# A change to a kernel

A Trainium2 kernel in Tile. Each change is traced through the code before it is run; then its result is given, and at the end why.

## The inputs

From the reference program:

~~~python
D_MODEL = 1024
BATCH = 1
SEQ = 1024
DEPTH = 2
N_MIXERS = 2
N_A_LAYERS = (DEPTH + 1) // 2
N_B_LAYERS = DEPTH // 2
DN_HEADS = 8
DN_HEAD_DIM = 128
DN_KEY = DN_HEADS * DN_HEAD_DIM
DN_VAL = DN_HEADS * DN_HEAD_DIM
DN_QKV = 2 * DN_KEY + DN_VAL
DN_IN = DN_QKV + DN_VAL + 2 * DN_HEADS
DN_CONV = 4
DN_CHUNK = 64
CF_CH = D_MODEL
CF_KERNEL = 31
FF_DIM = 4 * D_MODEL
ALPHA = (2.0 * DEPTH) ** 0.25
BETA_INIT = (8.0 * DEPTH) ** -0.25
N_MOD = 6
LN_EPS = 1e-5
RMS_EPS = 1e-6
L2_EPS = 1e-6
kernel_name = "hybrid_gdn_conformer_deepnorm_adaln"
_drawn_inputs = setup_inputs
def setup_inputs(seed: int = 0) -> dict:
    key = jax.random.key(seed)
    ks = jax.random.split(key, 24)
    nrm = jax.random.normal
    f32 = jnp.float32
    x = nrm(ks[0], (BATCH, SEQ, D_MODEL), f32)
    c = nrm(ks[1], (BATCH, D_MODEL), f32)
    ada_w = nrm(ks[2], (DEPTH, D_MODEL, N_MOD * D_MODEL), f32) * (0.1 * D_MODEL ** -0.5)
    ada_b = nrm(ks[3], (DEPTH, N_MOD * D_MODEL), f32) * 0.01
    ln_g = 1.0 + 0.01 * nrm(ks[4], (DEPTH, 2, D_MODEL), f32)
    ln_b = 0.01 * nrm(ks[5], (DEPTH, 2, D_MODEL), f32)
    dn_w_in = nrm(ks[6], (N_A_LAYERS, D_MODEL, DN_IN), f32) * D_MODEL ** -0.5
    dn_conv_w = nrm(ks[7], (N_A_LAYERS, DN_CONV, DN_QKV), f32) * DN_CONV ** -0.5
    dn_a_log = jnp.log(jax.random.uniform(ks[8], (N_A_LAYERS, DN_HEADS), f32, 1.0, 16.0))
    dt = jnp.exp(jax.random.uniform(ks[9], (N_A_LAYERS, DN_HEADS), f32, float(np.log(1e-3)), float(np.log(1e-1))))
    dn_dt_bias = dt + jnp.log(-jnp.expm1(-dt))
    dn_norm_w = 1.0 + 0.01 * nrm(ks[10], (N_A_LAYERS, DN_HEAD_DIM), f32)
    dn_w_out = nrm(ks[11], (N_A_LAYERS, DN_VAL, D_MODEL), f32) * (BETA_INIT * DN_VAL ** -0.5)
    cf_w_in = nrm(ks[12], (N_B_LAYERS, D_MODEL, 2 * CF_CH), f32) * D_MODEL ** -0.5
    cf_dw_w = nrm(ks[13], (N_B_LAYERS, CF_KERNEL, CF_CH), f32) * CF_KERNEL ** -0.5
    cf_dw_b = 0.01 * nrm(ks[14], (N_B_LAYERS, CF_CH), f32)
    cf_ln_g = 1.0 + 0.01 * nrm(ks[15], (N_B_LAYERS, CF_CH), f32)
    cf_ln_b = 0.01 * nrm(ks[16], (N_B_LAYERS, CF_CH), f32)
    cf_w_out = nrm(ks[17], (N_B_LAYERS, CF_CH, D_MODEL), f32) * (BETA_INIT * CF_CH ** -0.5)
    ff_w1 = nrm(ks[18], (DEPTH, D_MODEL, FF_DIM), f32) * D_MODEL ** -0.5
    ff_w2 = nrm(ks[19], (DEPTH, FF_DIM, D_MODEL), f32) * (BETA_INIT * FF_DIM ** -0.5)
    return {"x": x, "c": c, "ada_w": ada_w, "ada_b": ada_b, "ln_g": ln_g, "ln_b": ln_b,
            "dn_w_in": dn_w_in, "dn_conv_w": dn_conv_w, "dn_a_log": dn_a_log,
            "dn_dt_bias": dn_dt_bias, "dn_norm_w": dn_norm_w, "dn_w_out": dn_w_out,
            "cf_w_in": cf_w_in, "cf_dw_w": cf_dw_w, "cf_dw_b": cf_dw_b, "cf_ln_g": cf_ln_g,
            "cf_ln_b": cf_ln_b, "cf_w_out": cf_w_out, "ff_w1": ff_w1, "ff_w2": ff_w2}
def setup_inputs(seed=0):
    import zlib
    import numpy as np
    out = dict(_drawn_inputs(seed))
    spreads = {}
    factors = {'ada_b': 4.273,
     'ln_g': 2.77,
     'dn_norm_w': 36.327,
     'cf_dw_b': 8.0,
     'cf_ln_g': 64.0,
     'cf_ln_b': 64.0,
     'ln_b': 6.63}
    for name, (base, spread) in spreads.items():
        noise = np.random.default_rng([zlib.crc32(name.encode()), seed]).standard_normal(out[name].shape)
        drawn = base * np.exp(spread * noise) if base else spread * noise
        out[name] = __import__('jax').numpy.asarray(drawn.astype(out[name].dtype))
    for name, factor in factors.items():
        out[name] = (out[name] * factor).astype(out[name].dtype)
    return out
~~~

## The kernel

This version passes the check below. Parts that the changes do not touch are left out, as marked.

~~~python
from contextlib import ExitStack
import numpy as np
import concourse.bass as bass
import concourse.tile as tile
from concourse import mybir
from concourse._compat import with_exitstack
F32 = mybir.dt.float32
F32R = mybir.dt.float32r
AF = mybir.ActivationFunctionType
ALU = mybir.AluOpType
PSUM = bass.MemoryType.PSUM
DRAM = bass.MemoryType.DRAM
P = 128
D = 1024
S = 1024
KT = D // P
HALF = 512
NH = 8
NCH = S // P
NC2 = NCH // 2
CONV = 4
CFK = 31
FF = 4096
ALPHA = 4.0 ** 0.25
LN_EPS = 1e-5
RMS_EPS = 1e-6
L2_EPS = 1e-6
NB = 16
SKEW1 = 7
W_LEAD = (2.2, 0.95, 0.75)
ADA_AT = (-1.0, 0.6)
ADA_DENSE = 14
UP_AT = (0.02, 0.1, 0.2, 0.3)
RES_AT = (0.05,)
CF_AT = (0.02, 0.15, 0.25)
TAP = (0.23, 0.23)
TOK_AT = (0.0, 0.1, 0.15, 0.3)
ROWS_AT = (0.0, 0.1)
BACK_AT = (0.0, 0.12, 0.25, 0.35, 0.45, 0.6)
LN = {'ln00_0': (0.2, 0.6, 3.1, 4.3, 0.35), 'ln00_1': (0.3, 0.6, 3.1, 4.3, 0.35), 'ln01_0': (0.3, 0.6, 3.1, 4.3, 0.35), 'ln01_1': (0.3, 0.6, 3.1, 4.3, 0.35), 'lncf0': (0.1, 0.6, 3.1, 4.3, 0.35), 'lncf1': (0.1, 0.6, 3.1, 4.3, 0.35), 'ln10_0': (0.3, 0.6, 3.1, 4.3, 0.35), 'ln10_1': (0.3, 0.6, 3.1, 4.3, 0.35)}
EACH = ((7, 5, 5, 5, 5, 5, 5, 5), (0, 0, 0, 0, 8, 7, 7, 7))
COVER = (7, 14, 7)
LAST_AT = ((0.3, 0.4, 0.45, 0.6, 1.0, 1.1), (1.1, 1.2, 1.25, 1.4, 1.8, 1.9), (1.9, 2.0, 2.05, 2.2, 2.6, 2.7), (2.7, 2.8, 2.85, 3.0, 3.4, 3.5))
FIN_AT = ((0.1, 0.2, 0.25, 0.4, 0.7, 1.0), (0.25, 0.35, 0.4, 0.55, 0.85, 1.15), (-0.95, -0.85, 0.1, 0.2, 0.5, 0.6), (-0.85, -0.75, 0.2, 0.3, 0.6, 0.7))
W_HI = 0.02
W_LO = 0.37
CONV_AT = (0.02, 0.04, 0.207, 0.29, 0.33)
PREP_AT = (0.0, 0.03, 0.05, 0.12, 0.14, 0.17, 0.22, 0.25, 0.38, 0.41, 0.46, 0.49, 0.52)
DECAY_AT = (0.5, 0.95, 1.04)
SUB_AT = 0.15
INV_AT = (0.05, 0.12, 0.155, 0.2178, 0.2528, 0.3156, 0.3506, 0.4133, 0.4483, 0.5111, 0.5461, 0.6089, 0.6439, 0.7067, 0.7417, 0.8044, 0.8394, 0.9022, 0.9372)
SCAN_AT = (0.0, 0.035, 0.0833, 0.1183, 0.1667, 0.2017, 0.25, 0.285, 0.3333, 0.3683, 0.4167, 0.4517, 0.5, 0.535, 0.5833, 0.6183, 0.6667, 0.7017, 0.75, 0.785, 0.8333, 0.8683, 0.9167, 0.9517)
OUT_AT = (0.04, 0.2, 0.6, 0.63)
Z_AT = 0.03
DNO_AT = 0.03
OG_AT = 4.65
LATE_AT = (19.2, 19.8)
G0_AT = (-0.87, -0.86, -0.85, -0.83, -0.8, 0.85, 0.88, 0.9, 0.95)
FIRST_AT = ((-1.0, -0.96, -0.92, -0.88, -0.84), (-0.88, -0.84, -0.8, -0.76, -0.72), (-0.76, -0.72, -0.68, -0.64, -0.6), (-0.64, -0.6, -0.56, -0.52, -0.48), (-0.52, -0.48, -0.44, -0.4, -0.36), (-0.4, -0.36, -0.32, -0.28, -0.24), (-0.28, -0.24, -0.2, -0.16, -0.12))
W_FIRST = ((-0.8, -0.392, -0.252),)
H0_AT = (0.5, 1.5, 2.3, 2.8, 3.5, 4.5, 5.5, 6.2)
G1_AT = (0.02, 0.05, 0.1, 0.14, 0.2, 0.24, 0.64, 0.7, 0.75, 0.8)
PLAN = {0: (3, 0, ()), 1: (1, 2, ()), 2: (1, 2, ()), 3: (0, 3, ()), 4: (3, 1, ()), 16: (0, 2, ()), 17: (0, 2, (3,)), 18: (0, 0, (6, 0, 4, 7, 1))}
C_ADAB = 0
C_LNG = C_ADAB + 96
C_LNB = C_LNG + 32
C_CONV = C_LNB + 32
C_NORM = C_CONV + 96
C_DW = C_NORM + 1
C_DWB = C_DW + 8 * CFK
C_CG = C_DWB + 8
C_CB = C_CG + 8
NCOLS = C_CB + 8
K_ID = 0
K_TRI = 1
K_STR = 2
K_LOW = 3
NCONST = 4
CONSTW = NCONST * P + NB * NB + 8
_mark = lambda s: None
@with_exitstack
def tile_hybrid(ctx, tc, xT, c, adaT, cols, rows, gates, w_gate, w_first, w_dn, w_dno, w_cf, w_cfo,
                w_1, w_2, consts, out):
    nc = tc.nc
    ve, sc, te, gp = nc.vector, nc.scalar, nc.tensor, nc.gpsimd
    uid = [0]
    def nm(s):
        uid[0] += 1
        return f"{s}_{uid[0]}"
    class Bufs:
        def __init__(self, name, **tags):
            self.stack = ExitStack()
            self.pool, self.tags = self.stack.enter_context(tc.tile_pool(name=name, bufs=1)), tags
        def __call__(self, tag, n=HALF, dt=F32, p=P):
            return self.pool.tile([p, n] if isinstance(n, int) else [p] + n, dt, name=nm(tag), tag=tag,
                                  bufs=self.tags.get(tag, 1))
        def close(self):
            self.stack.close()
    cb = Bufs("const")
    hb = Bufs("act", tz=3, lo=20)
    wb = Bufs("weights", raw=3, whi=2, wlo=2)
    sm = Bufs("small", st=2, mv=2, lnst=2, lnrow=2, rs=2, nb=2, ssk=2, ssq=2, nk=2, br2=6, eq=6, gl=6, ss=3, Rt=2, vt=2)
    dr = ctx.enter_context(tc.tile_pool(name="dr", bufs=1, space=DRAM))
    pstack = ExitStack()
    banks = {}
    def psum_phase(**tags):
        pstack.close()
        banks["pool"] = pstack.enter_context(tc.tile_pool(name=nm("psum"), bufs=1, space=PSUM))
        banks.update(tags)
    def bank(tag):
        return banks["pool"].tile([P, HALF], F32, name=nm(tag), tag=tag, bufs=banks[tag])
    psum_phase(pd=2, pp=2, pi=2, ps=2)
    def blk(j):
        return slice(j * P, (j + 1) * P)
    def half_of(hf):
        return slice(hf * HALF, (hf + 1) * HALF)
    count = {}
    def did(*key):
        count[key] = count.get(key, 0) + 1
    def need(*key, n):
        assert count.get(key, 0) >= n, key
    mod = [[cb(f"mod{l}_{j}", KT) for j in range(6)] for l in range(2)]
    condb = cb("condb", D)
    def raw_tile(ap):
        raw = wb("raw", 1024)
        nc.sync.dma_start(raw, ap)
        return raw
    def ada(l, j, k):
        ada_sum(raw_tile(adaT[l, j * KT + k]), l, j, k)
    def ada_sum(raw, l, j, k):
        did("ada", l, j)
        ve.tensor_tensor_reduce(out=raw, in0=raw, in1=condb, op0=ALU.mult, op1=ALU.add,
                                scale=1.0, scalar=0.0, accum_out=mod[l][j][:, k:k + 1])
        a = C_ADAB + l * 48 + j * KT + k
        m = mod[l][j][:, k:k + 1]
        ve.scalar_tensor_tensor(m, m, 1.0 if j in (1, 2, 4, 5) else 0.0, col[:, a:a + 1], op0=ALU.add, op1=ALU.add)
    ada_left = [(l, j, k) for l, j in ((0, 2), (0, 3), (0, 4), (0, 5), (1, 0), (1, 1), (1, 2), (1, 3), (1, 4), (1, 5))
                for k in range(KT)]
    def ada_some(n):
        for _ in range(min(n, len(ada_left))):
            ada(*ada_left.pop(0))
    def load_w(ap):
        raw = raw_tile(ap)
        hi = wb("whi", 1024, F32R)
        sc.copy(hi, raw)
        lo = wb("wlo", 1024, F32R)
        ve.tensor_tensor(lo, raw, hi.bitcast(F32), op=ALU.subtract)
        return hi, lo
    def mm3(ps, w, off, acts, first=True, last=True):
        n = len(acts)
        for i, (ah, al) in enumerate(acts):
            s_ = slice(off + i * P, off + (i + 1) * P)
            te.matmul(ps, lhsT=w[0][:, s_], rhs=ah, start=(first and i == 0), stop=False)
            te.matmul(ps, lhsT=w[0][:, s_], rhs=al, start=False, stop=False)
            te.matmul(ps, lhsT=w[1][:, s_], rhs=ah, start=False, stop=(last and i == n - 1))
    H = [[None] * KT, [None] * KT]
    AX = [[None] * KT, [None] * KT]
    def ax_tile(k, hf):
        return hb(f"ax{k}_{hf}")
    def lo_of(lo, x32, hi):
        ve.tensor_tensor(lo, x32, hi.bitcast(F32), op=ALU.subtract)
    def put_h(k, hf, hi_op, x32):
        hi, lo = hb(f"hh{k}_{hf}", dt=F32R), hb("lo", dt=F32R)
        hi_op(hi)
        lo_of(lo, x32, hi)
        H[hf][k] = (hi, lo)
    def power(o, i, e):
        gp.tensor_tensor(o, i, expo[e][:, 0:i.shape[1]], op=ALU.pow)
    def resid(ps, k, hf, g):
        ve.scalar_tensor_tensor(AX[hf][k], ps, g[:, k:k + 1], AX[hf][k], op0=ALU.mult, op1=ALU.add)
    def x_again(k, hf):
        AX[hf][k] = ax_tile(k, hf)
        nc.sync.dma_start(AX[hf][k], xT[k][:, half_of(hf)])
        gp.tensor_scalar(AX[hf][k], AX[hf][k], ALPHA, None, op0=ALU.mult)
    def out_tile(w_dram, g, k, hf, per=0):
        w = load_w(w_dram[k])
        ada_some(per)
        ps = bank("pd")
        for j in range(KT):
            mm3(ps, w, j * P, [H[hf][j]], j == 0, j == KT - 1)
            if j < KT - 1:
                yield
        resid(ps, k, hf, g)
        yield
    def run(g):
        for _ in g:
            pass
    def out_proj(w_dram, g, hf, per=0):
        for k in range(KT):
            run(out_tile(w_dram, g, k, hf, per))
    _mark('ada0')
    nc.sync.dma_start(condb, c.broadcast_to([P, D]))
    sc.activation(condb, condb, AF.Silu)
    col = cb("col", NCOLS)
    nc.sync.dma_start(col, cols)
    def h0(k, hf):
        t = hb("tz")
        nc.sync.dma_start(t, xT[k][:, half_of(hf)])
        s_, b_ = mod[0][1][:, k:k + 1], mod[0][0][:, k:k + 1]
        x32 = hb("tz")
        sc.activation(x32, t, AF.Identity, bias=b_, scale=s_)
        put_h(k, hf, lambda hi: sc.activation(hi, t, AF.Identity, bias=b_, scale=s_), x32)
    first = [bank(t) for t in ("pd", "pd", "pp", "pp", "pi", "pi", "ps", "ps")]
    for k in range(KT):
        ada(0, 0, k)
        ada(0, 1, k)
        h0(k, 0)
        w = load_w(w_first[k])
        for n, ps in enumerate(first):
            mm3(ps, w, n * P, [H[0][k]], k == 0, k == KT - 1)
    kcl = cb("kcl", CONSTW)
    nc.sync.dma_start(kcl, consts)
    kc = kcl[:, 0:NCONST * P].rearrange("p (n m) -> p n m", m=P)
    low16 = kc[:, K_LOW, :]
    eye = kcl[:, NCONST * P:NCONST * P + NB * NB]
    blk_mask = kcl[:, NCONST * P + NB * NB:]
    gate_c = cb("gate_c", [2, NH])
    nc.sync.dma_start(gate_c, gates.rearrange("(o a) h -> o a h", o=1).broadcast_to([P, 2, NH]))
    ident = kc[:, K_ID, :]
    ones = cb("ones", 1)
    gp.memset(ones, 1.0)
    expo = {}
    for e in (0.5, -0.5):
        expo[e] = cb(nm("expo"), NC2)
        gp.memset(expo[e], e)
    dp = Bufs("dnp")
    db = Bufs("dn", pre=2, k=4, q=4, v=2, NT=2, A=2, Xc=2, o=2, gb=2)
    VC = [P, NC2, P]
    GS = [P, NH, NC2]
    future = dp("future", P)
    ve.tensor_scalar(future, kc[:, K_TRI, :], -1.0, 1.0e30, op0=ALU.add, op1=ALU.mult)
    nea = dp("nea", NH)
    sc.activation(nea, gate_c[:, 0, :], AF.Exp)
    ve.tensor_scalar(nea, nea, -1.0, None, op0=ALU.mult)
    hist = dp("hist", [24, CONV - 1])
    gp.memset(hist, 0.0)
    states = [dp(f"S{h}", P) for h in range(NH)]
    beta, gam, negam, kdec, gdr = {}, {}, {}, {}, {}
    def v3(t):
        return t.rearrange("p (c m) -> p c m", m=P)
    def bc_col(t2d):
        return t2d.unsqueeze(2).broadcast_to(VC)
    def flat(t):
        return t.rearrange("p h c -> p (h c)")
    def token_gates(hf):
        if hf == 0:
            ps = first[0]
        else:
            ps = yield
        gt = hb("tz")
        sc.copy(gt[0:16, :], ps[0:16, :])
        yield
        gps = bank("pp")
        for j in range(NC2):
            te.transpose(gps[:, j * 16:(j + 1) * 16], gt[0:16, blk(j)], ident[0:16, 0:16])
        yield
        gv = gps[:, 0:64].rearrange("p (c t h) -> p t h c", t=2, h=NH)
        def tile_(name):
            return dp(f"{name}{hf}", [NH, NC2])
        b_, gx, gy, gz, gq, gcol = [tile_(n) for n in ("beta", "gx", "gy", "gz", "gq", "gcol")]
        sc.activation(b_, gv[:, 0], AF.Sigmoid)
# ... lines 262 to 265 left out
        yield
        gp.tensor_scalar(gz, gy, 2.0, None, op0=ALU.add)
        yield
        ve.reciprocal(gz, gz)
# ... lines 270 to 272 left out
        for t_ in range(15, 0, -2):
            gp.tensor_mul(gq, gq, gz)
            gp.tensor_scalar(gq, gq, 2.0 / t_, None, op0=ALU.add)
        gp.tensor_mul(gq, gq, gy)
        gp.tensor_scalar(gx, gx, 0.0, None, op0=ALU.max)
        gp.tensor_add(gq, gq, gx)
        gp.tensor_tensor(gcol, gq, nea.unsqueeze(2).broadcast_to(GS), op=ALU.mult)
        yield
        n = NH * NC2
        ps = bank("pp")
        te.matmul(ps[:, 0:n], lhsT=kc[:, K_TRI, :], rhs=flat(gcol), start=True, stop=True)
        te.matmul(ps[:, n:2 * n], lhsT=kc[:, K_STR, :], rhs=flat(gcol), start=True, stop=True)
        yield
        gm, ng, kd = [tile_(x) for x in ("gam", "negam", "kdec")]
        ve.tensor_copy(flat(gm), ps[:, 0:n])
        sc.activation(flat(kd), ps[:, n:2 * n], AF.Exp)
        sc.activation(ng, gm, AF.Exp)
        yield
        ve.tensor_scalar(ng, ng, -1.0, None, op0=ALU.mult)
        ps = bank("pp")
        te.transpose(ps[0:n, 0:P], flat(gm), ident)
        yield
        grow = dp("grow", P, p=n)
        ve.tensor_copy(grow, ps[0:n, 0:P])
        d = dr.tile([NH, HALF], F32, name=nm("gdr"))
        nc.sync.dma_start(d.rearrange("h (c p) -> (h c) p", p=P), grow)
        beta[hf], gam[hf], negam[hf], kdec[hf], gdr[hf] = b_, gm, ng, kd, d
        yield
    def split_w(ap, d):
        raw = raw_tile(ap)
        yield
        hi = wb("whi", 1024, F32R)
        sc.copy(hi, raw)
        yield
        lo = wb("wlo", 1024, F32R)
        ve.tensor_tensor(lo, raw, hi.bitcast(F32), op=ALU.subtract)
        d["w"] = (hi, lo)
        yield
    def dense_mm(d, hf, v):
        ps = bank("pd")
        for j in range(KT):
            assert count.get(("h", hf, j), 0) == v
            mm3(ps, d["w"], j * P, [H[hf][j]], j == 0, j == KT - 1)
            if j == KT - 1:
                d["ps"] = ps
            yield
    def conv(d, nt, hf, tag, out):
        ps = d["ps"]
        pre = db("pre", HALF + CONV - 1)
        gp.tensor_copy(pre[:, 0:CONV - 1], hist[:, nt, :])
        sc.copy(pre[:, CONV - 1:], ps)
        if hf == 0:
            gp.tensor_copy(hist[:, nt, :], pre[:, HALF:])
        a = db(tag)
        b_ = C_CONV + nt * CONV
        sc.activation(a, ps, AF.Copy, scale=col[:, b_ + 3:b_ + 4])
        yield
        for j in range(3):
            ve.scalar_tensor_tensor(a, pre[:, j:j + HALF], col[:, b_ + j:b_ + j + 1], a,
                                    op0=ALU.mult, op1=ALU.add)
            yield
# ... lines 334 to 336 left out
    def z_out(d, h, hf):
        AX[hf][h] = ax_tile(h, hf)
        sc.activation(AX[hf][h], d["ps"], AF.Silu)
        yield
    def dno_out(d, k, hf):
        need("ada", 0, 2, n=KT)
        resid(d["ps"], k, hf, mod[0][2])
        yield
    def temp(kind, u):
        i = {"V": u % 2, "kd": 2 + u % 3, "E": 5 + u % 3}[kind]
        return hb(f"ax{i}_{1 if u < 10 else 0}")
    def head_decay(u, d):
        hf, h = divmod(u, NH)
        gb = db("gb")
        nc.sync.dma_start(gb, gdr[hf][h:h + 1, :].broadcast_to([P, HALF]))
        yield
        E = temp("E", u)
# ... lines 354 to 359 left out
        gl = d["gl"] = sm("gl", NC2)
# ... lines 361 to 363 left out
    def head_prep(u, d):
        hf, h = divmod(u, NH)
        k = d["k"]
        kd = temp("kd", u)
        ssk, ssq = sm("ssk", NC2), sm("ssq", NC2)
# ... lines 369 to 374 left out
        gp.tensor_scalar(ssk, ssk, L2_EPS, None, op0=ALU.add)
# ... lines 376 to 380 left out
        nk = sm("nk", NC2)
        power(nk, ssk, 0.5)
        br2 = d["br2"] = sm("br2", NC2)
# ... lines 384 to 386 left out
        NT = d["NT"] = db("NT")
# ... lines 388 to 391 left out
        d_in = dr.tile([NC2, pitch], F32, name=nm("d_in"), tag="d_in", bufs=2)
        nc.sync.dma_start(bass.AP(d_in.tensor, d_in.offset, [[P, P], [pitch, NC2], [1, P]]), v3(NT))
        A = d["A"] = db("A", [NB, NB], p=32)
# ... lines 395 to 406 left out
        gp.tensor_scalar(ssq, ssq, L2_EPS, None, op0=ALU.add)
# ... lines 408 to 413 left out
        ve.tensor_tensor(v3(vn), v3(ps), bc_col(nk), op=ALU.mult)
        d["vn"] = vn
        eq = d["eq"] = sm("eq", NC2)
# ... lines 417 to 428 left out
    def head_sub(u, d):
        A, X, T = d["A"], db("X", [NB, NB], p=32), db("T", [NB, NB], p=32)
# ... lines 431 to 437 left out
        d_out = dr.tile([32, NB * NB], F32, name=nm("d_out"), tag="d_out", bufs=2)
        nc.sync.dma_start(d_out, X.rearrange("p a b -> p (a b)"))
        Xc = d["Xc"] = db("Xc", [NC2, NB])
        nc.sync.dma_start(Xc, bass.AP(d_out.tensor, d_out.offset, [[NB, P], [8 * NB * NB, NC2], [1, NB]]))
        yield
    def head_inv(u, d):
        NT = d["NT"]
        V, VT, W = temp("V", u), db("VT"), db("W")
        sh = [P, NC2, 8, NB]
        ve.tensor_tensor(V.rearrange("p (c j b) -> p c j b", c=NC2, j=8), d["Xc"].unsqueeze(2).broadcast_to(sh),
                         blk_mask.unsqueeze(1).unsqueeze(3).broadcast_to(sh), op=ALU.mult)
        yield
        def transposed(n):
            ps = bank("pi")
            for j in range(NC2):
                te.transpose(ps[0:n, j * n:(j + 1) * n], V[0:n, j * P:j * P + n], ident[0:n, 0:n])
            yield
            sc.copy(VT[0:n].rearrange("p (c m) -> p c m", c=NC2)[:, :, 0:n],
                    ps[0:n, 0:NC2 * n].rearrange("p (c m) -> p c m", c=NC2))
            yield
        def at(t, j, r, c, n):
            return t[r:r + n, j * P + c:j * P + c + n]
        yield from transposed(P)
# ... lines 461 to 472 left out
        for b_, n in ((32, P), (64, 64)):
            yield from transposed(n)
            w = bank("pi")
            for j in range(NC2):
                for r in range(0, P, 2 * b_):
                    te.matmul(at(w, j, r + b_, r, b_), lhsT=at(NT, j, r, r + b_, b_), rhs=at(VT, j, r, r, b_),
                              start=True, stop=True)
            yield
# ... lines 481 to 484 left out
            for j in range(NC2):
                for r in range(0, P, 2 * b_):
                    te.matmul(at(x, j, r, r + b_, b_), lhsT=at(W, j, r + b_, r, b_), rhs=at(V, j, r + b_, r + b_, b_),
                              start=True, stop=True)
            yield
# ... lines 490 to 495 left out
    def head_scan(u, d):
        hf, h = divmod(u, NH)
        k, vn = d["k"], d["vn"]
        o_tok = db("o")
        ss = sm("ss", NC2)
        need("scan", h, n=hf)
        St = states[h]
        for j in range(NC2):
            ch = hf * NC2 + j
            cs = blk(j)
            if ch == 0:
                Rt = vn[:, cs]
                yield
            else:
                pp = bank("ps")
                te.matmul(pp[:, 0:P], lhsT=k[:, cs], rhs=St, start=True, stop=True)
                yield
                Rt = sm("Rt", P)
                ve.scalar_tensor_tensor(Rt, pp[:, 0:P], negam[hf][:, h, j:j + 1], vn[:, cs], op0=ALU.mult, op1=ALU.add)
            yield
            pu = bank("ps")
            te.matmul(pu[:, 0:P], lhsT=d["V"][:, cs], rhs=Rt, start=True, stop=True)
            yield
            vt = sm("vt", P)
            ve.tensor_scalar(vt, pu[:, 0:P], d["br2"][:, j:j + 1], None, op0=ALU.mult)
            yield
            if ch < NCH - 1:
                pS = bank("ps")
                te.matmul(pS[:, 0:P], lhsT=d["kd"][:, cs], rhs=vt, start=True, stop=True)
            po = bank("ps")
            if ch:
                te.matmul(po[:, 0:P], lhsT=d["qs"][:, cs], rhs=St, start=True, stop=False)
            te.matmul(po[:, 0:P], lhsT=d["kq"][:, cs], rhs=vt, start=(ch == 0), stop=True)
            yield
            if ch < NCH - 1:
                if ch == 0:
                    ve.tensor_copy(St, pS[:, 0:P])
                else:
                    ve.scalar_tensor_tensor(St, St, d["gl"][:, j:j + 1], pS[:, 0:P], op0=ALU.mult, op1=ALU.add)
            sc.copy(o_tok[:, cs], po[:, 0:P])
            sc.activation(po[:, 0:P], po[:, 0:P], AF.Square, accum_out=ss[:, j:j + 1])
            if j == NC2 - 1:
                d["o"], d["ss"] = o_tok, ss
                did("scan", h)
            yield
    def head_out(u, d):
        hf, h = divmod(u, NH)
        o, ss = d["o"], d["ss"]
        ve.scalar_tensor_tensor(ss, ss, 1.0 / P, d["eq"], op0=ALU.mult, op1=ALU.add)
        power(ss, ss, -0.5)
        yield
        ve.tensor_tensor(v3(o), v3(o), bc_col(ss), op=ALU.mult)
        yield
        ps = bank("ps")
        for j in range(NC2):
            te.transpose(ps[:, blk(j)], o[:, blk(j)], ident)
        yield
        ve.scalar_tensor_tensor(AX[hf][h], ps, col[:, C_NORM:C_NORM + 1], AX[hf][h], op0=ALU.mult, op1=ALU.mult)
        did("out", hf, h)
        yield
    def once(f, *a):
        f(*a)
        yield
    events = []
    def add(lab, g, *times):
        for t_ in times:
            events.append((t_, len(events), lab, g))
    def spaced(a, b, n):
        return [a + (b - a) * i / n for i in range(n)]
    last = list(W_FIRST)
    def tile_events(lab, ap, hf, t0, dur, post, *post_at):
        d = {}
        add(lab, split_w(ap, d), *last.pop(0))
        if not last:
            last.append((t0 - dur, t0 + W_HI * dur, t0 + W_LO * dur))
        add(lab, dense_mm(d, hf, 2 if lab == "dno0" else 1), *[t0 + (i + 0.5) * dur / KT for i in range(KT)])
        add(lab, post(d), *[t0 + dur + p_ for p_ in post_at])
    def proj_events(u, tag, t0, dur):
        hf, h = divmod(u, NH)
        nt = {"q": 0, "k": 8, "v": 16}[tag] + h
        tile_events(f"proj{hf}{h}", w_dn[nt], hf, t0, dur, lambda d: conv(d, nt, hf, tag, heads[u]), *CONV_AT)
    def z_events(i, t0, dur):
        hf, h = divmod(i, NH)
        add(f"z{hf}", once(ada_some, 1), t0)
        tile_events(f"z{hf}", w_dn[24 + h], hf, t0, dur, lambda d: z_out(d, h, hf), Z_AT)
    def gate_events(t0, dur):
        g = token_gates(1)
        d = {}
        def post(d):
            g.send(None)
            g.send(d["ps"])
            yield
            yield from g
        tile_events("gates1", w_gate, 1, t0, dur, post, *G1_AT)
    def x_new(k):
        need("h", 0, k, n=2)
        x_again(k, 0)
    def dno_events(k, t0, dur):
        x_at, r_at = (LATE_AT[0], LATE_AT[1] - t0 - dur) if k in (1, 2, 5) else (t0 - 0.3, DNO_AT)
        add("dno0", once(x_new, k), x_at)
        add("dno0", once(ada_some, 1), t0)
        tile_events("dno0", w_dno[k], 0, t0, dur, lambda d: dno_out(d, k, 0), r_at)
# ... lines 598 to 606 left out
    for t_ in range(19):
        np_, nz, ks = plan[t_]
        dur = 1.0 / (np_ + nz + len(ks) + (t_ == 7))
        at = t_
        if t_ == 7:
            gate_events(at, dur)
            at += dur
        for _ in range(nz):
            z_events(zs, at, dur)
            zs, at = zs + 1, at + dur
        for _ in range(np_):
            proj_events(*order[done], at, dur)
            done, at = done + 1, at + dur
        for k in ks:
            dno_events(k, at, dur)
            at += dur
    for u in range(2 * NH):
        n = f"{u // 8}{u % 8}"
        add("prep" + n, head_decay(u, heads[u]), *[max(u + p_, 0.98 + p_ / 100) for p_ in DECAY_AT])
        add("prep" + n, head_prep(u, heads[u]), *[u + 1 + p_ for p_ in PREP_AT])
        add("inv" + n, head_sub(u, heads[u]), u + 1 + SUB_AT)
        add("inv" + n, head_inv(u, heads[u]), *[u + 2 + p_ for p_ in INV_AT])
        add("scan" + n, head_scan(u, heads[u]), *[u + 3 + p_ for p_ in SCAN_AT])
        add("scan" + n, head_out(u, heads[u]), *[u + 4 + p_ for p_ in OUT_AT])
    def h1(k):
        h0(k, 1)
        did("h", 1, k)
    for k in range(KT):
        count["h", 0, k] = 1
        add("h0B", once(h1, k), H0_AT[k])
    def og(k, hf):
        need("out", hf, k, n=1)
        did("h", hf, k)
        put_h(k, hf, lambda hi: sc.copy(hi, AX[hf][k]), AX[hf][k])
    for k in range(KT):
        add("og", once(og, k, 0), max(k + OG_AT, 8.1 + k * 0.1))
        add("og", once(og, k, 1), max(k + 8 + OG_AT, 18.1 + k * 0.1))
    add("gates0", token_gates(0), -1, *G0_AT)
    with tc.manual_schedule(engines={mybir.EngineType.PE, mybir.EngineType.DVE, mybir.EngineType.Activation}):
        for _, _, lab, g in sorted(events, key=lambda e: e[:2]):
            _mark(lab)
            next(g, None)
    db.close()
    dp.close()
    psum_phase(pd=3, pp=5)
    lb = Bufs("ln", tl=4)
    mb = Bufs("mlp", xh=4, xl=4, ts=2, cv=8, u=4)
    chist = cb("chist", [KT, CFK - 1])
    gp.memset(chist, 0.0)
    CV = [[None] * KT, [None] * KT]
    events.clear()
    goal = {}
    def ver(hf):
        return goal.get(("ln", hf), 0)
    def dense(lab, w_dram, t0, dur, mm, n, *posts):
        d = {}
        add(lab, split_w(w_dram, d), *[t0 - o * dur for o in W_LEAD])
        add(lab, mm(d), *[t0 + (i + 0.5) * dur / n for i in range(n)])
        if ada_todo and (t0 < ADA_DENSE or t0 % 2 == 0):
            add("ada", ada_steps(*ada_todo.pop(0)), t0 + ADA_AT[0], t0 + ADA_AT[1])
        for g, at, offs in posts:
            add(lab, g(d), *[t0 + at * dur + o for o in offs])
    ada_todo, ada_left[:] = list(ada_left), []
    def ada_steps(l, j, k):
        raw = raw_tile(adaT[l, j * KT + k])
        yield
        ada_sum(raw, l, j, k)
        yield
    def wide_mm(hf, v):
        def mm(d):
            ps = bank("pd")
            for j in range(KT):
                need("h", hf, n=(v - 1) * KT + j + 1)
                mm3(ps, d["w"], j * P, [H[hf][j]], j == 0, j == KT - 1)
                if j == KT - 1:
                    d[0] = ps
                if j % 2:
                    yield
        return mm
    def res_post(ps, k, hf, l, j, v):
        goal["ax", hf] = goal.get(("ax", hf), 0) + 1
        def post(d):
            need("axn", hf, n=(v - 1) * KT + k + 1)
            need("ada", l, j, n=KT)
            resid(d[ps], k, hf, mod[l][j])
            did("ax", hf)
            yield
        return post
    def out_job(lab, w_dram, k, hf, l, t0, v):
        dense(lab, w_dram[k], t0, 1.0, wide_mm(hf, v), 4, (res_post(0, k, hf, l, 2, v), 1.0, RES_AT))
    def up_job(l, ci, f, hf, hid, t0):
        v = ver(hf)
        def post(d):
            r = hb("tz")
            sc.activation(r, d[0], AF.Relu)
            yield
            hi, lo = mb("xh", dt=F32R), mb("xl", dt=F32R)
            sc.activation(hi, r, AF.Square)
            yield
            s_ = mb("ts")
            sc.activation(s_, r, AF.Square)
            yield
            lo_of(lo, s_, hi)
            hid.append((hi, lo))
            yield
        dense(f"m{l}_up{hf}", w_1[l, ci * 4 + f], t0, 1.0, wide_mm(hf, v), 4, (post, 1.0, UP_AT))
    def hid_mm(hid, late, c0=0, c1=HALF):
        def mm(d):
            ps = [bank("pd"), bank("pd")]
            steps = [(0, 0, 3), (1, 0, 3), (0, 3, 4), (1, 3, 4)] if late else [(0, 0, 2), (0, 2, 4), (1, 0, 2), (1, 2, 4)]
            for j, a, b in steps:
                assert len(hid) >= b
                mm3(ps[j][:, 0:c1 - c0], d["w"], j * 512 + a * P, [(h[:, c0:c1], l[:, c0:c1]) for h, l in hid[a:b]],
                    a == 0, b == 4)
                if b == 4:
                    d[j] = ps[j]
                yield
        return mm
    def dn_job(l, ci, q, hf, hid, t0):
        dense(f"m{l}_dn{hf}", w_2[l, ci, q], t0, 1.0, hid_mm(hid, q == 0), 4,
              *[(res_post(j, q * 2 + j, hf, l, 5, ver(hf)), (0.5, 0.75)[q == 0] if j == 0 else 1.0, RES_AT) for j in range(2)])
    def cf_job(hf, ct, t0):
        d = {}
        v = ver(hf)
        for i in range(2):
            def keep(e, i=i):
                d[i] = e[0]
                yield
            dense(f"cfin{hf}", w_cf[i * KT + ct], t0 + i, 1.0, wide_mm(hf, v), 4, (keep, 1.0, (0.0,)))
        def post():
            sg = hb("tz")
            sc.activation(sg, d[1], AF.Sigmoid)
            yield
            u = mb("u", HALF + CFK - 1)
            gp.tensor_copy(u[:, 0:CFK - 1], chist[:, ct, :])
            need("cf", ct, n=hf)
            ve.tensor_tensor(u[:, CFK - 1:], d[0], sg, op=ALU.mult)
            if hf == 0:
                gp.tensor_copy(chist[:, ct, :], u[:, HALF:])
            did("cf", ct)
            yield
            cv = mb("cv")
            b_ = C_DW + ct * CFK
            sc.activation(cv, u[:, CFK - 1:], AF.Identity, bias=col[:, C_DWB + ct:C_DWB + ct + 1],
                          scale=col[:, b_ + CFK - 1:b_ + CFK])
            yield
            for j in range(CFK - 1):
                ve.scalar_tensor_tensor(cv, u[:, j:j + HALF], col[:, b_ + j:b_ + j + 1], cv,
                                        op0=ALU.mult, op1=ALU.add)
                if j == CFK - 2:
                    CV[hf][ct] = cv
                    did("cv", hf)
                yield
        at = max(t0 + 2 + CF_AT[2], conv_end[0])
        conv_end[0] = at + TAP[hf] * (CFK - 1)
        add(f"conv{hf}", post(), t0 + 2 + CF_AT[0], t0 + 2 + CF_AT[1], at, *spaced(at + 0.1, conv_end[0] + 0.1, CFK - 1))
    conv_end = [0.0]
    def ln_stats(r, tt, d, rs, nb):
        st = sm("st", [2, 6])
        pss = d["ps"] = []
        for g in range(2):
            ps = bank("pp")
            for j in range(4):
                te.transpose(ps[:, blk(j)], r[g * 4 + j][:, blk(tt)], ident)
            pss.append(ps)
            yield
            if g == 0:
                ve.bn_stats(st[:, 0, :], ps)
                yield
        ve.bn_stats(st[:, 1, :], pss[1])
        mv = sm("mv", 2)
        ve.bn_aggr(mv, st)
        gp.tensor_scalar(rs, mv[:, 1:2], LN_EPS, None, op0=ALU.add)
        power(rs, rs, -0.5)
        gp.tensor_scalar(nb, mv[:, 0:1], rs, -1.0, op0=ALU.mult, op1=ALU.mult)
        d.update(mv=mv, rs=rs, nb=nb)
        yield
    def ln_job(lab, hf, src, evac, t0):
        n_ax = goal.get(("ax", hf), 0)
        key = ("cv" if src is CV else "ax", hf)
        n = KT if src is CV else n_ax
        s, ds = {}, [{} for _ in range(4)]
        def tok(tt):
            need(*key, n=n if lab == "ln00_0" else n - 4)
            if not s:
                s["st"] = sm("lnst", [2, 4])
            stats = ln_stats(src[hf], tt, ds[tt], s["st"][:, 0, tt:tt + 1], s["st"][:, 1, tt:tt + 1])
            for i, _ in enumerate(stats):
                yield
                if i == 1:
                    need(*key, n=n)
        def rows_():
            assert all("rs" in d for d in ds)
            s["r"] = list(src[hf])
            ps = bank("pp")
            te.transpose(ps[0:8, 0:P], s["st"].rearrange("p a t -> p (a t)"), ident)
            yield
            t = sm("lnrow", P, p=8)
            sc.copy(t, ps[0:8, 0:P])
            d = dr.tile([8, P], F32, name=nm("lnd"), tag="lnd", bufs=2)
            nc.sync.dma_start(d, t)
            s["b"] = [hb("lo"), hb("lo")]
            for a in range(2):
                nc.sync.dma_start(s["b"][a], bass.AP(d.tensor, d.offset + a * HALF, [[0, P], [1, HALF]]))
            yield
        def back(k):
            t = lb("tl")
            ve.tensor_tensor(t, s["r"][k], s["b"][0], op=ALU.mult)
            yield
            ve.tensor_tensor(t, t, s["b"][1], op=ALU.add)
            yield
            yield from evac(k, t)
        at, tok_p, rows_t, back_t, back_p = LN[lab]
# ... lines 820 to 839 left out
    lnc = {}
    def ln_mod(lab, hf, l, which, t0):
        def evac(k, t):
            sg, sb, ag, ab = [lnc[l, which][:, i, k:k + 1] for i in range(4)]
            hi, lo = hb(f"hh{k}_{hf}", dt=F32R), hb("lo", dt=F32R)
            sc.activation(hi, t, AF.Identity, bias=sb, scale=sg)
            yield
            AX[hf][k] = ax_tile(k, hf)
            sc.activation(AX[hf][k], t, AF.Identity, bias=ab, scale=ag)
            did("axn", hf)
            yield
            sc.activation(t, t, AF.Identity, bias=sb, scale=sg)
            yield
            lo_of(lo, t, hi)
            H[hf][k] = (hi, lo)
            did("h", hf)
            yield
        if (l, which) not in seen:
            seen.add((l, which))
            add(lab, once(mod_cols, l, which), t0 + LN[lab][3] - 3.0)
        ln_job(lab, hf, AX, evac, t0)
    seen = set()
    def ln_silu(lab, hf, t0):
        def evac(k, t):
            sc.activation(t, t, AF.Silu, bias=col[:, C_CB + k:C_CB + k + 1], scale=col[:, C_CG + k:C_CG + k + 1])
            yield
            hi, lo = hb(f"hh{k}_{hf}", dt=F32R), hb("lo", dt=F32R)
            sc.copy(hi, t)
            yield
            yield
            lo_of(lo, t, hi)
            H[hf][k] = (hi, lo)
            did("h", hf)
            did("axn", hf)
            yield
        ln_job(lab, hf, CV, evac, t0)
    now = [0.0]
    def tick(n=1):
        now[0] += n
        return now[0] - n
    def pieces(l, ci, hf):
        hid = []
        return [lambda t, f=f: up_job(l, ci, f, hf, hid, t) for f in range(4)] + \
               [lambda t, q=q: dn_job(l, ci, q, hf, hid, t) for q in range(KT // 2)]
    rest = [k for k in (1, 2, 5) if k not in PLAN[18][2]]
    for k in rest:
# ... lines 886 to 888 left out
    count["h", 0] = count["h", 1] = count["axn", 0] = count["axn", 1] = KT
    goal["ln", 0] = goal["ln", 1] = 1
    for k in rest:
        out_job("dno0", w_dno, k, 0, 0, tick(), 1)
    ln_mod("ln00_0", 0, 0, 0, now[0])
    for k in range(KT):
        out_job("dno1", w_dno, k, 1, 0, tick(), 1)
    fill = [p_ for ci in range(1, 8) for p_ in pieces(0, ci, 1)]
    todo = pieces(0, 0, 0)
    ln_mod("ln00_1", 1, 0, 0, now[0])
    todo += pieces(0, 0, 1) + [p_ for ci in range(1, 8) for p_ in pieces(0, ci, 0)]
    for p_ in todo:
        p_(tick())
    def take(n):
        for _ in range(n):
            fill.pop(0)(tick())
    def window(hf, t_next):
        for ct in range(KT):
            take(EACH[hf][ct])
            cf_job(hf, ct, tick(2))
        take(len(fill) - COVER[hf])
        ln_silu(f"lncf{hf}", hf, max(now[0], conv_end[0]))
    ln_mod("ln01_0", 0, 0, 1, now[0])
    window(0, 0)
    take(len(fill))
    ln_mod("ln01_1", 1, 0, 1, now[0])
    for k in range(KT):
        out_job("cfo0", w_cfo, k, 0, 1, tick(), ver(0))
    ln_mod("ln10_0", 0, 1, 0, now[0])
    fill = [p_ for ci in range(SKEW1) for p_ in pieces(1, ci, 0)]
    window(1, 0)
    take(COVER[2])
    for k in range(KT):
        out_job("cfo1", w_cfo, k, 1, 1, tick(), ver(1))
    ln_mod("ln10_1", 1, 1, 0, now[0])
    take(len(fill))
    for p_ in [p_ for ci in range(7) for p_ in pieces(1, ci, 1)] + [p_ for ci in range(SKEW1, 8) for p_ in pieces(1, ci, 0)]:
        p_(tick())
    rw = []
    def load_rows():
        for i in range(2):
            for g in range(2):
                t = mb("cv")
                nc.sync.dma_start(t, rows[i:i + 1, half_of(g)].broadcast_to([P, HALF]))
                rw.append(t)
    def ln_last(hf, tt, n):
        need("ax", hf, n=n - 4)
        d = {}
        for i, _ in enumerate(ln_stats(AX[hf], tt, d, sm("rs", 1), sm("nb", 1))):
            yield
            if i == 1:
                need("ax", hf, n=n)
        t0 = (hf * 4 + tt) * P
        xn = [hb("lo"), hb("lo")]
        for g in range(2):
            if g and tt % 2 == 0:
                sc.activation(xn[g], d["ps"][g], AF.Identity, bias=d["nb"], scale=d["rs"])
                gp.tensor_tensor(xn[g], xn[g], rw[g], op=ALU.mult)
                gp.tensor_tensor(xn[g], xn[g], rw[2 + g], op=ALU.add)
            else:
                ve.scalar_tensor_tensor(xn[g], d["ps"][g], d["mv"][:, 0:1], rw[g], op0=ALU.subtract, op1=ALU.mult)
                ve.scalar_tensor_tensor(xn[g], xn[g], d["rs"], rw[2 + g], op0=ALU.mult, op1=ALU.add)
            nc.sync.dma_start(out[t0:t0 + P, half_of(g)], xn[g])
            yield
    def last_job(q, dp_, hid, t0):
        qs = slice(q * 256, (q + 1) * 256)
        def post(j):
            def f(d):
                k = dp_ * 2 + j
                ve.scalar_tensor_tensor(AX[1][k][:, qs], d[j][:, 0:256], mod[1][5][:, k:k + 1], AX[1][k][:, qs],
                                        op0=ALU.mult, op1=ALU.add)
                did("ax", 1)
                yield
            return f
        late = q == 0 and dp_ == 0
        dense("m1_last", w_2[1, 7, dp_], t0, 0.5, hid_mm(hid, late, q * 256, q * 256 + 256), 4,
              (post(0), 0.75 if late else 0.5, RES_AT), (post(1), 1.0, RES_AT))
    add("rows", once(load_rows), now[0] - 8)
    hid = []
    for tt in range(4):
        add("fin0", ln_last(0, tt, goal["ax", 0]), *[now[0] + o for o in LAST_AT[tt]])
    for f in range(4):
        up_job(1, 7, f, 1, hid, tick())
    n = goal["ax", 1]
    for q in range(2):
# ... lines 974 to 978 left out
        for _, _, lab, g in sorted(events, key=lambda e: e[:2]):
# ... lines 980 to 986 left out
def _wtiles(w):
    k, n = w.shape
    return np.ascontiguousarray(w.reshape(k // P, P, n // P, P).transpose(2, 1, 0, 3)).reshape(n // P, P, k)
def _cols(v):
    return v.reshape(-1, P).T
def _consts():
    i = np.arange(P)
    r, c_ = i[:, None], i[None, :]
    m = [r == c_, r <= c_, r > c_, ((r // NB) % 2 == 1) & (c_ // NB == r // NB - 1),
         np.broadcast_to(np.eye(NB).reshape(1, -1), (P, NB * NB)), r // NB == np.arange(8)[None, :]]
    return np.concatenate([a.astype(np.float32) for a in m], axis=1)
# ... lines 998 to 1025 left out
def kernel(**inputs):
# ... lines 1027 to 1031 left out
    for name, a in layout(**{k: np.asarray(v) for k, v in inputs.items()}).items():
        a = np.ascontiguousarray(a)
        arrays[f"in_{name}_dram"] = a
        args.append(nc.dram_tensor(f"in_{name}_dram", a.shape, mybir.dt.from_np(a.dtype), kind="ExternalInput").ap())
    args.append(nc.dram_tensor("out_0_dram", (S, D), F32, kind="ExternalOutput").ap())
# ... lines 1037 to 1041 left out
~~~

## The check

Each version is built for the chip and then run in the instruction-level simulator with its race detector on. The run must end, and the outputs must be finite and agree with the reference within bounds. A version can fail by a data race, a semaphore race, a deadlock, NaN or inf, wrong values, a read of memory that it has not written, or a refusal by the build. The simulator fills memory that was never written with NaN and refuses most reads of bytes that still belong to an earlier tile. Tile gives a tile its slot at its first write; tiles of one tag take their slots in the order in which the code first writes them, while other ready work may be reordered; a deadlock over slots is found when the kernel is built.

## Change 1, to the kernel above

~~~diff
--- before.py
+++ after.py
@@ -27,6 +27,9 @@
 L2_EPS = 1e-6
 NB = 16
 SKEW1 = 7
+TL = 3
+TS = 1
+UB = 3
 W_LEAD = (2.2, 0.95, 0.75)
 ADA_AT = (-1.0, 0.6)
 ADA_DENSE = 14
@@ -125,8 +128,12 @@
         raw = wb("raw", 1024)
         nc.sync.dma_start(raw, ap)
         return raw
-    def ada(l, j, k):
-        ada_sum(raw_tile(adaT[l, j * KT + k]), l, j, k)
+    def ada(l, j, k, raw=None):
+        if raw is None:
+            raw = raw_tile(adaT[l, j * KT + k])
+        else:
+            nc.sync.dma_start(raw, adaT[l, j * KT + k])
+        ada_sum(raw, l, j, k)
     def ada_sum(raw, l, j, k):
         did("ada", l, j)
         ve.tensor_tensor_reduce(out=raw, in0=raw, in1=condb, op0=ALU.mult, op1=ALU.add,
@@ -193,21 +200,24 @@
     sc.activation(condb, condb, AF.Silu)
     col = cb("col", NCOLS)
     nc.sync.dma_start(col, cols)
-    def h0(k, hf):
-        t = hb("tz")
+    def h0(k, hf, b=None):
+        b = b or hb
+        t = b("tz")
         nc.sync.dma_start(t, xT[k][:, half_of(hf)])
         s_, b_ = mod[0][1][:, k:k + 1], mod[0][0][:, k:k + 1]
-        x32 = hb("tz")
+        x32 = b("tz")
         sc.activation(x32, t, AF.Identity, bias=b_, scale=s_)
         put_h(k, hf, lambda hi: sc.activation(hi, t, AF.Identity, bias=b_, scale=s_), x32)
+    sb = Bufs("start", raw=6, tz=6)
     first = [bank(t) for t in ("pd", "pd", "pp", "pp", "pi", "pi", "ps", "ps")]
     for k in range(KT):
-        ada(0, 0, k)
-        ada(0, 1, k)
-        h0(k, 0)
+        ada(0, 0, k, sb("raw", D))
+        ada(0, 1, k, sb("raw", D))
+        h0(k, 0, sb)
         w = load_w(w_first[k])
         for n, ps in enumerate(first):
             mm3(ps, w, n * P, [H[0][k]], k == 0, k == KT - 1)
+    sb.close()
     kcl = cb("kcl", CONSTW)
     nc.sync.dma_start(kcl, consts)
     kc = kcl[:, 0:NCONST * P].rearrange("p (n m) -> p n m", m=P)
@@ -298,13 +308,13 @@
         nc.sync.dma_start(d.rearrange("h (c p) -> (h c) p", p=P), grow)
         beta[hf], gam[hf], negam[hf], kdec[hf], gdr[hf] = b_, gm, ng, kd, d
         yield
-    def split_w(ap, d):
+    def split_w(ap, d, b=wb):
         raw = raw_tile(ap)
         yield
-        hi = wb("whi", 1024, F32R)
+        hi = b("whi", 1024, F32R)
         sc.copy(hi, raw)
         yield
-        lo = wb("wlo", 1024, F32R)
+        lo = b("wlo", 1024, F32R)
         ve.tensor_tensor(lo, raw, hi.bitcast(F32), op=ALU.subtract)
         d["w"] = (hi, lo)
         yield
@@ -649,18 +659,20 @@
     db.close()
     dp.close()
     psum_phase(pd=3, pp=5)
-    lb = Bufs("ln", tl=4)
-    mb = Bufs("mlp", xh=4, xl=4, ts=2, cv=8, u=4)
+    lb = Bufs("ln", tl=TL)
+    mb = Bufs("mlp", xh=4, xl=4, ts=TS, cv=8, u=UB)
     chist = cb("chist", [KT, CFK - 1])
     gp.memset(chist, 0.0)
     CV = [[None] * KT, [None] * KT]
     events.clear()
     goal = {}
+    turn = [0]
     def ver(hf):
         return goal.get(("ln", hf), 0)
     def dense(lab, w_dram, t0, dur, mm, n, *posts):
         d = {}
-        add(lab, split_w(w_dram, d), *[t0 - o * dur for o in W_LEAD])
+        turn[0] = (turn[0] + 1) % 3
+        add(lab, split_w(w_dram, d, lb if turn[0] == 0 else wb), *[t0 - o * dur for o in W_LEAD])
         add(lab, mm(d), *[t0 + (i + 0.5) * dur / n for i in range(n)])
         if ada_todo and (t0 < ADA_DENSE or t0 % 2 == 0):
             add("ada", ada_steps(*ada_todo.pop(0)), t0 + ADA_AT[0], t0 + ADA_AT[1])
@@ -713,7 +725,9 @@
     def hid_mm(hid, late, c0=0, c1=HALF):
         def mm(d):
             ps = [bank("pd"), bank("pd")]
-            steps = [(0, 0, 3), (1, 0, 3), (0, 3, 4), (1, 3, 4)] if late else [(0, 0, 2), (0, 2, 4), (1, 0, 2), (1, 2, 4)]
+            steps = [(0, 0, 2), (0, 2, 4), (1, 0, 2), (1, 2, 4)]
+            if late:
+                steps = [(0, 0, 3), (1, 0, 3), (0, 3, 4), (1, 3, 4)]
             for j, a, b in steps:
                 assert len(hid) >= b
                 mm3(ps[j][:, 0:c1 - c0], d["w"], j * 512 + a * P, [(h[:, c0:c1], l[:, c0:c1]) for h, l in hid[a:b]],
@@ -723,8 +737,9 @@
                 yield
         return mm
     def dn_job(l, ci, q, hf, hid, t0):
+        ends = (0.75 if q == 0 else 0.5, 1.0)
         dense(f"m{l}_dn{hf}", w_2[l, ci, q], t0, 1.0, hid_mm(hid, q == 0), 4,
-              *[(res_post(j, q * 2 + j, hf, l, 5, ver(hf)), (0.5, 0.75)[q == 0] if j == 0 else 1.0, RES_AT) for j in range(2)])
+              *[(res_post(j, q * 2 + j, hf, l, 5, ver(hf)), ends[j], RES_AT) for j in range(2)])
     def cf_job(hf, ct, t0):
         d = {}
         v = ver(hf)
@@ -759,7 +774,8 @@
                 yield
         at = max(t0 + 2 + CF_AT[2], conv_end[0])
         conv_end[0] = at + TAP[hf] * (CFK - 1)
-        add(f"conv{hf}", post(), t0 + 2 + CF_AT[0], t0 + 2 + CF_AT[1], at, *spaced(at + 0.1, conv_end[0] + 0.1, CFK - 1))
+        add(f"conv{hf}", post(), t0 + 2 + CF_AT[0], t0 + 2 + CF_AT[1], at,
+            *spaced(at + 0.1, conv_end[0] + 0.1, CFK - 1))
     conv_end = [0.0]
     def ln_stats(r, tt, d, rs, nb):
         st = sm("st", [2, 6])
@@ -915,15 +931,16 @@
     for k in range(KT):
         out_job("cfo0", w_cfo, k, 0, 1, tick(), ver(0))
     ln_mod("ln10_0", 0, 1, 0, now[0])
-    fill = [p_ for ci in range(SKEW1) for p_ in pieces(1, ci, 0)]
+    fill = [p_ for ci in range(8) for p_ in pieces(1, ci, 0)]
     window(1, 0)
     take(COVER[2])
     for k in range(KT):
         out_job("cfo1", w_cfo, k, 1, 1, tick(), ver(1))
     ln_mod("ln10_1", 1, 1, 0, now[0])
     take(len(fill))
-    for p_ in [p_ for ci in range(7) for p_ in pieces(1, ci, 1)] + [p_ for ci in range(SKEW1, 8) for p_ in pieces(1, ci, 0)]:
-        p_(tick())
+    for ci in range(7):
+        for p_ in pieces(1, ci, 1):
+            p_(tick())
     rw = []
     def load_rows():
         for i in range(2):
~~~

### Trace

1. Diff in order.
- `TL = 3`, `TS = 1`, `UB = 3`: new slot counts.
- `ada`: optional `raw` tile, filled by a sync DMA.
- `h0`: optional pool for its two `tz` tiles.
- New pool `sb` ("start", raw=6, tz=6) around the first loop, then closed.
- `split_w`: optional pool for `whi`/`wlo`.
- `tl` 4 to 3, `ts` 2 to 1, `u` 4 to 3.
- `dense`: every third job puts `whi`/`wlo` in `lb`, one slot each by `self.tags.get(tag, 1)`.
- `hid_mm`, `dn_job` and the `conv` add: rewritten.
- `fill` covers ci 0..7 for half 0 of layer 1; the tail runs only ci 0..6 of half 1.

2. `ada` and `h0`. `sb("raw", D)` is [128, 1024] F32, the shape of `condb`. The DMA writes it before `tensor_tensor_reduce` reads it. `ada_some` passes three arguments, so `raw` is None and the old path runs. `b = b or hb`: `Bufs` defines no truth or length method, so `sb` is kept. `h1` passes nothing and gets `hb`. The stored `H[0][k]` pair comes from `hb` in `put_h`, so nothing used after `sb.close()` lives in `sb`.

3. First loop slots. k=0 takes two raws and two tz, k=2 ends the sixth of each, k=3 reuses the tiles of k=0. The readers of those are the k=0 reduces and activations plus `lo_of`, all traced earlier. No cycle. Size: 6*4096 + 6*2048 = 36864 bytes, freed before `dp` and `db` open.

4. Weight slots in the second phase. A job at t0 writes `whi` at t0-0.95, `wlo` at t0-0.75, and its last matmul is at t0+0.875. The next `lb` job is three later and writes at t0+2.05, after that matmul. In `wb`, two slots hold jobs n and n+1; job n+3 reuses n's slot, also at t0+2.05. For `last_job` with dur 0.5 the reuse is at t0+1.5-0.475 = t0+1.025, against a last matmul at t0+0.4375. Both close. `raw` stays in `wb` with its old times.

5. `ts` with one slot. `up_job` writes `s_` at offset 0.2 and reads it in `lo_of` at 0.3. The next up job is a whole tick later. This closes. The life of `tl` depends on the `back` times in `ln_job`, whose scheduling lines are left out, so three slots there cannot be decided.

6. Space in the second phase, bytes per partition.
- const: 384 (mod) + 4096 + 2116 + 3104 + 64 + 4 + 32 + 960 = 10760; `lnc` is created in left-out lines, 512 if it is four [4, 8] tiles, giving 11272.
- act: 3 + 20 + 16 + 16 = 55 tiles of 2048 = 112640.
- weights: 7*4096 = 28672.
- small: 3696 from its printed tags.
- ln: 3*2048 + 2*4096 = 14336.
- mlp: 8*2048 + 2048 + 8*2048 + 3*2168 = 41320.
The sum is 211936. The Trainium skill's SBUF page gives about 208 KiB usable, about 212,800, leaving about 900. Rounding each small tile to 32 bytes would cost about 740 more, which still fits. Tight, but no refusal follows from the printed tiles.

7. Rewrites. In `hid_mm` the two step lists keep their conditions. `ends` is (0.75, 1.0) for q=0 and (0.5, 1.0) otherwise, as before. The `conv` add only breaks a line.

8. New `fill`: 64 pieces. `EACH[1]` takes 29, then `take(64-29-14)` = 21, then 7, and 7 after `ln10_1`. Half 0's ci=7 now runs in order and half 1's ci 0..6 after it. Each hidden list is local to `pieces`, and `ver(hf)` is read at job creation. The ada pops have the same order up to the first layer-1 down job. No assertion falls from this. `goal["ax", 0]` is read after all these jobs.

9. Is `u` with three slots enough? In `cf_job`, the second event of `post`, at t0+2.15, first writes `u` by `gp.tensor_copy(u[:, 0:CFK - 1], chist[:, ct, :])` and then by `ve.tensor_tensor(u[:, CFK - 1:], d[0], sg, ...)`. The tile stays alive through 30 taps, `ve.scalar_tensor_tensor(cv, u[:, j:j + HALF], ...)`. The taps lie at `at`+0.1+0.23*j, and `at` is at least t0+2.25.

10. Window 0 by hand: `EACH[0]` puts at least 5 pieces before each cf job, so starts are 7 ticks apart, and a conv lasts 6.9. ct=0 is written at 2.15 and last read at 9.02 after its start; ct=1 is written at 9.15. At most about one `u` is live. That window closes.

11. Window 1, start T: `EACH[1]` begins 0, 0, 0, 0, so cf jobs start at T, T+2, T+4, T+6. The `u` writes are at T+2.15, T+4.15, T+6.15 and T+8.15. For ct=0 `at` = T+2.25 at the earliest, and tap 29 is at T+2.35+6.67 = T+9.02. At T+8.15 only taps 0..25 of ct=0 are emitted; taps 26..29 come at T+8.33 to T+9.02. ct=1 and ct=2 have not started tapping. Tiles 0, 1 and 2 all still have readers when the fourth is first written. Four slots held them; three do not. With four, the next write (ct=4) is at T+18.15, when ct=0 and ct=1 are finished.

12. Does anything let the fourth write proceed? Its slot needs the release of tile 0, which needs tap 29 of ct=0 on DVE. The `gp` copy waits for that release, and `ve.tensor_tensor` into the fourth tile waits too. That DVE instruction is emitted at T+8.15, ahead of taps 26..29. The first phase pins PE, DVE and Activation by `tc.manual_schedule(...)`. The second event loop stands indented under left-out lines 974 to 978, so its `with` line is not visible, but its sorted event list has the same form. With DVE in emission order, the multiply waits for a tap queued behind it: a cycle. Moving the copy on GpSimd alone does not help, because the multiply stays in front of the taps on DVE.

13. The remaining places are `mb` and `lb` at the end: `load_rows` takes four `cv` tiles from `mb` as before, and where `lb` closes is left out.

14. Weighing: the `u` shortage in window 1 is met on every run of that order, and would show as a slot deadlock when the kernel is built. Space is tight but adds up below the limit, and `tl` is undecided. The forecast is a deadlock on the fourth `u` tile of `conv1`; the doubt left is the unseen `with` line of the second phase.

Verdict before the run: it deadlocks (chance of passing: 12 in 100).

### Result

The version deadlocked.

~~~text
DeadlockException: Deadlock detected!
Tile u_2984_14933 (needed by I-14934, InstTensorCopy from kernel.py::756) is waiting for a slot of tag 'u' of pool 'mlp' (bufs=3); all of that tag's slots are held by u_2914_14602, u_2932_14701, u_2963_14828.
Tile raw_2995_14998 (needed by I-14999, InstDMACopy from kernel.py::129) is waiting for a slot of tag 'raw' of pool 'weights' (bufs=3); all of that tag's slots are held by raw_2973_14867, raw_2980_14912, raw_2986_14953.
If the tiles on a line above must be live at the same time, raise bufs= for their tag or give some of them another tag.
  line 1054, in kernel: with _tile.TileContext(nc) as tc:
~~~

## Trying a fix

Steps 11 and 12 found this: u_2984_14933 is the fourth `u` of window 1, and u_2914_14602, u_2932_14701 and u_2963_14828 are the three holders. The `raw` line is likely its consequence. Restoring four slots needs 2168 bytes against about 900 left, so the write must come later.

~~~diff
--- before.py
+++ after.py
@@ -775,5 +775,6 @@
         at = max(t0 + 2 + CF_AT[2], conv_end[0])
         conv_end[0] = at + TAP[hf] * (CFK - 1)
-        add(f"conv{hf}", post(), t0 + 2 + CF_AT[0], t0 + 2 + CF_AT[1], at,
+        u_at = max(t0 + 2 + CF_AT[1], at - (UB - 1) * TAP[hf] * (CFK - 1))
+        add(f"conv{hf}", post(), t0 + 2 + CF_AT[0], u_at, at,
             *spaced(at + 0.1, conv_end[0] + 0.1, CFK - 1))
     conv_end = [0.0]
~~~

Each convolution lasts 6.9, so `at` minus 13.8 never precedes the end of the convolution three before. The fourth write moves from T+8.15 to T+9.15, after tap 29 at T+9.02; ct=4 still writes at T+18.15. Its `pd` bank and `sg` live one tick longer, but at T+9.125 two of three banks are free. Space is unchanged. Unseen lines and a hidden later fault leave doubt. Chance of passing: 80 in 100.

The patched version passed the check.

The run confirms that three `u` slots suffice once the fourth write is emitted after tap 29; it was not run on a chip. The patch cures the fault and keeps the whole change, giving up one tick of early `u` filling. "so the write must come later" is too strong: freeing about 1270 bytes elsewhere, or about 2020 if each tile is padded to 32 bytes as step 6 considers, would also do, for instance the 2048 bytes of `Rt` and `vt`, which in the printed lines only the first phase uses. The about 900 left assumes an unseen `lnc` size.

## Why change 1 failed

The first half of the rule is in the message, and the second is read from the code: a tile whose tag has all its slots held waits for a release, and the build stops if the reads that lead to that release are queued behind an instruction that needs the new tile. In the passing kernel `u=4` gave each of the first four conv jobs of `window(1, 0)` its own slot, so none waited on another's taps.

On a chip. The build stops while the instructions are being ordered, so no program exists and nothing reaches a chip.

The trace in hindsight. The forecast was right. Steps 11 and 12 decided it: the write that comes before the oldest tile's last tap, and the multiply queued ahead of those taps. The `raw` line was not foreseen; it likely follows from the same stall.

Step 12 rested on the left-out `with` line of the second phase, and the message fits its reading without printing that line. The patched version keeps `TL = 3`, `TS = 1` and `UB = 3` and passes, which settles what step 5 left open about `tl`, confirms its one-slot `ts`, and shows that the space of step 6 suffices, though not its exact sum.

To carry over. When a slot count is lowered in a hand-ordered schedule, find the window where the most tiles of the tag are live at once, often where the producers come closest together, and compare in emission order the first write that needs a reused slot with the last read of the oldest tile. Here the sparse window was safe and the dense one was not.
